# A change to a kernel

A Trainium2 kernel in raw Bass. Each change is traced through the code before it is run; then its result is given, and at the end why.

## The inputs

From the reference program:

~~~python
D_MODEL = 1024
BATCH = 1
SEQ = 512
DEPTH = 2
CHUNK = 64
SB_BLOCK = 128
EPS = 1e-6
GLA_HEADS = 4
GLA_HEAD_K = 64
GLA_HEAD_V = 128
GLA_DK = GLA_HEADS * GLA_HEAD_K
GLA_DV = GLA_HEADS * GLA_HEAD_V
GLA_GATE_RANK = 16
GLA_GATE_NORMALIZER = 16.0
SB_HEADS = 8
SB_HEAD_DIM = 64
SB_D = SB_HEADS * SB_HEAD_DIM
MIX_WIDTH = GLA_DV + SB_D
IN_WIDTH = 2 * GLA_DK + 2 * GLA_DV + GLA_GATE_RANK + 3 * SB_D
CONV_WIDTH = 31
D_FF = -(-8 * D_MODEL // (3 * 256)) * 256
N_EVEN = (DEPTH + 1) // 2
N_ODD = DEPTH // 2
N_MIXERS = 2
HEAD_DIM = 64
V_DIM = 2 * HEAD_DIM
N_HEADS = D_MODEL // V_DIM
QK_WIDTH = N_HEADS * 2 * HEAD_DIM
V_WIDTH = N_HEADS * V_DIM
ROT_DIM = HEAD_DIM // 4
ROPE_THETA = 500000.0
Q_BLOCK = 128
CONV_WIDTH_2 = 3
CONV_DIM = D_MODEL
D_FF_2 = 4 * D_MODEL
N_ATTN = (DEPTH + 1) // 2
N_CONV = DEPTH // 2
_drawn_inputs = setup_inputs
def setup_inputs(seed=0):
    out = dict(first_inputs(seed))
    for name, value in second_inputs(seed + 1).items():
        if name != "x":
            out[name + "_2"] = value
    return out
def setup_inputs(seed=0):
    import zlib
    import numpy as np
    out = dict(_drawn_inputs(seed))
    spreads = {}
    factors = {'hy_sb_q_norm': 4.013,
     'hy_sb_k_norm': 4.421,
     'attn_lambda_q2_2': 7.912,
     'attn_lambda_k2_2': 6.676,
     'attn_subln_g_2': 4.758,
     'norm_mixer_post_2': 3.661,
     'norm_mlp_pre_2': 3.684,
     'norm_mlp_post_2': 3.978,
     'attn_lambda_q1_2': 64.0,
     'attn_lambda_k1_2': 8.0}
    for name, (base, spread) in spreads.items():
        noise = np.random.default_rng([zlib.crc32(name.encode()), seed]).standard_normal(out[name].shape)
        drawn = base * np.exp(spread * noise) if base else spread * noise
        out[name] = __import__('jax').numpy.asarray(drawn.astype(out[name].dtype))
    for name, factor in factors.items():
        out[name] = (out[name] * factor).astype(out[name].dtype)
    return out
~~~

## The kernel

This version passes the check below. Parts that the changes do not touch are left out, as marked.

~~~python
from contextlib import ExitStack
import numpy as np
import concourse.bass as bass
from concourse import mybir
F32 = mybir.dt.float32
F32R = mybir.dt.float32r
ACT = mybir.ActivationFunctionType
ALU = mybir.AluOpType
AX = mybir.AxisListType
P = 128
T = 512
D = 1024
KB = D // P
TB = T // P
# ... lines 15 to 17 left out
RING = 4
PART = D // 2
WARM = 5
AHEAD = 2
TAPS = 31
SHIFTS = 4
GROUPS = (5, 5, 5, 5, 5, 5, 6, 7)
TAP_GROUPS = max(GROUPS)
TAPS_PE = SHIFTS * TAP_GROUPS
# ... lines 27 to 32 stand in the diff
PIVOT = 2
CENTERED = 5
FF_GROUPS = (8, 8, 6)
MLP_GROUPS = 4
SB_HEADS, DA_HEADS, GLA_HEADS = 8, 8, 4
SB_PAIRS = SB_HEADS // 2
# ... lines 39 to 41 left out
T_GV, T_GR, T_SV, T_SB, T_WO = 4, 8, 12, 16, 24
# ... lines 43 to 51 left out
T_SC = T_MLP0 + 64
# ... lines 53 to 78 left out
DO_ENDS = [q for q, (n, k) in enumerate(DO_UNITS) if k == KB - 1 or k == EARLY - 1 and n < KB - 1]
class Tile:
    def __init__(self, n, rounds=0):
        self.n, self.rounds = n, rounds
        self.slot = n % RING
    def plus(self, d):
        return Tile(self.n + d, self.rounds)
    @property
    def count(self):
        return self.rounds * RING + (self.n + 1)
    @property
    def loaded(self):
        return self.rounds * 16 + 16 * (self.n // RING + 1)
def build(nc, x_t, stream, w_glr, w_gate, vecs, consts, taps, out_t):
    with ExitStack() as ctx:
# ... lines 94 to 97 left out
        ps = ctx.enter_context(nc.psum_tensor("ps", [P, 8, 512], F32))
        flat = ps[:].rearrange("p b c -> p (b c)")
        h = sb("h", [P, KB, T])
        xh, xl = sb("xh", [P, KB, T], F32R), sb("xl", [P, KB, T], F32R)
# ... lines 102 to 104 left out
        yh, yl = sb("yh", [P, KB, T], F32R), sb("yl", [P, KB, T], F32R)
        raw = sb("raw", [P, RING, D])
        whi, wlo = sb("whi", [P, RING, D], F32R), sb("wlo", [P, RING, D], F32R)
# ... lines 108 to 113 left out
        rrow = sb("rrow", [P, T])
        lncol = sb("lncol", [P, TB])
        rcol = sb("rcol", [P, TB])
        nlam = sb("nlam", [P, 1])
        lamt = sb("lamt", [P, 2, 2])
        def cst(name, rows=slice(None), cols=None):
            a, n = _consts[name]
            return const[rows, a:a + (cols or n)]
# ... lines 122 to 129 left out
        def arena(**shapes):
            scope = ExitStack()
            with scope:
                return {k: scope.enter_context(nc.sbuf_tensor(k, [P] + list(v[:-1] if v[-1] is F32R else v),
                                                              F32R if v[-1] is F32R else F32))
                        for k, v in shapes.items()}
        A = {}
# ... lines 137 to 144 stand in the diff
                           sl=(2, 1280), sp=(2, 1280), spl=(2, 1280, F32R)))
            A.update(arena(_sraw=(2, T), _ssq=(2, T), _srr=(2, T), _sqn=(2, T), _vp=(TB, P), _pad2=(256,),
                           sph=(2, 1280, F32R)))
        A.update(arena(tg=(2, T), ts=(2, T), tu=(2, T), th=(2, T)))
        A.update(arena(t3=(2, T), ub=(2, T + PAD), u4=(3, SHIFTS, COPY), cv=(KB, T), mu=(T,), s1=(T,)))
        A.update(arena(dv=(TB, D), draw=(2, T), dsh=(2, T), dq=(2, 2, T), vh=(2, TB, P), ex=(2, 2, T),
                       da=(2, T), aT=(1280,), dot=(T,), nm=(2, 2), sm=(2, 2), rc=(2, 2),
                       r1=(2, 1)))
        A.update(arena(m=(KB, T), mr=(2, T), mh=(2, T), cb=(2, T), cc=(2, T), cx=(2, T), uc=(2, T + 2),
                       cy=(2, T)))
        loaded = [sem(f"weight_loaded{s}") for s in range(RING)]
        whi_ready = sem("whi_ready")
        wlo_ready = sem("wlo_ready")
        tile_done = sem("tile_done")
        evac_done = sem("evac_done")
        x_in = [sem(f"x_in{k}") for k in range(KB)]
        small_in = [sem(f"small_in{k}") for k in range(4)]
        part_in = [sem(f"part_in{j}") for j in range(RING)]
        xh_ready, x_ready = sem("xh_ready"), sem("x_ready")
# ... lines 164 to 167 left out
        ln_ready, rrow_ready, rcol_ready = sem("ln_ready"), sem("rrow_ready"), sem("rcol_ready")
        lncol_ready = sem("lncol_ready")
        h_added = sem("h_added")
        h_added_pool = sem("h_added_pool")
        h_summed = sem("h_summed")
        h_added_act = sem("h_added_act")
        post_t = sem("post_t")
        stored = sem("stored")
        S = {}
        def s(name):
# ... lines 178 to 184 stand in the diff
                  "sb_o sb_yh sb_yl "
                  "taps_in u4_in0 u4_in1 u4_in2 pw_t1 pw_t2 pw_sg pw_u pw_zero u4_act u4_pool cv_pe cv_chain cv_done piv_sum piv_mm piv_ready cen_ready cen_sq "
                  "ln_s1 ln_acc mean_mm mean_neg mean_sq ln_var cen_again ln_t ln_s "
                  "lam_p lam_s lam_e lam_ready "
                  "da_sh da_shs da_rc da_qn da_vh da_s da_max da_exp da_rcp da_r1 da_t da_a da_T da_aT da_o da_sq da_sum "
                  "da_ln da_rr da_ot do_part do_sum sc_u sc_y sc_zero").split():
# ... lines 191 to 201 left out
        ACC, at = {}, 0
# ... lines 203 to 213 left out
        def _(sp):
            for name in CREDITED:
                sp.sem_inc(s(name), CREDIT)
            pre = slice(_cols["pre"], _cols["pre"] + 64)
            sp.dma_start(vec[:, pre], vecs[:, pre]).then_inc(small_in[0], 16)
            def x_block(k):
                sp.dma_start(h[:, k], x_t[k * P:(k + 1) * P, :]).then_inc(x_in[k], 16)
            def first_part(k):
                j, c = k // 2, slice(k % 2 * PART, k % 2 * PART + PART)
                sp.dma_start(raw[:, j, c], stream[j, :, c]).then_inc(loaded[j] if k % 2 else part_in[j], 16)
# ... lines 224 to 233 stand in the diff
                sp.dma_start(raw[:, j], stream[bass.ds(r * RING + j, 1)].rearrange("a p c -> (a p) c"))\
                  .then_inc(loaded[j], 16)
            def spread(b):
                arrived = s(f"u4_in{b % 3}")
                sp.wait_ge(s("pw_u"), b + 1)
                if b >= 3:
                    sp.wait_ge(s("cv_pe"), 4 * (b - 2))
                for d in range(SHIFTS):
                    for i in range(4):
                        if b == KB - 1 and 4 * d + i >= LAST_SP:
                            continue
                        sp.dma_start(A["u4"][32 * d:32 * d + 32, b % 3, i], A["ub"][32 * i:32 * i + 32, b % 2, d:d + COPY])\
# ... lines 246 to 249 left out
            sp.wait_ge(tile_done, T_PW1)
# ... lines 251 to 263 left out
            for k in range(KB):
                if k in LAST_PE:
                    sp.wait_ge(h_added_act, LAST_PE.index(k) + 1)
                elif k in LAST_DVE:
                    sp.wait_ge(h_added, 8 * 3 + LAST_DVE.index(k) + 1)
                else:
                    sp.wait_ge(h_added_pool, LAST_POOL.index(k) + 1)
                sp.dma_start(out_t[k * P:(k + 1) * P, :], h[:, k]).then_inc(stored, 16)
            sp.wait_ge(stored, 16 * KB)
        @block.scalar
        def _(act):
            def split_hi(t):
                if t.n + RING >= NT:
                    return
                a = t.plus(RING)
                act.wait_ge(loaded[a.slot], a.loaded)
                act.wait_ge(tile_done, t.count)
                act.activation(whi[:, a.slot], raw[:, a.slot], ACT.Copy).then_inc(whi_ready, 1)
# ... lines 282 to 288 left out
            def pre_block(name, k):
                act.activation(xh[:, k], h[:, k], ACT.Copy, scale=col("pre", 8 * PRE[name] + k)).then_inc(xh_ready, 1)
                square_block(name, k, h[:, k])
            def inv_rms(name, n, preload=True, bank=4, out=None):
                if preload:
                    act.preload_act_table_set(LN_EXP)
                act.wait_ge(sum_ready, SUM[name] + 1)
                if SUM[name]:
                    act.wait_ge(rrow_ready, SUM[name])
                act.activation(lnb[:], ps[:, bank], ACT.Ln, scale=1.0 / n, bias=EPS).then_inc(ln_ready, 1)
                act.wait_ge(ln_ready, SUM[name] + 1)
                act.activation(rrow[:] if out is None else out, lnb[:], ACT.Exp, scale=-0.5).then_inc(rrow_ready, 1)
            def inv_rms_col(n, bank=5):
                act.wait_ge(colsum_ready, n)
                act.activation(lncol[:], ps[:, bank, 0:TB], ACT.Ln, scale=1.0 / D, bias=EPS).then_inc(lncol_ready, 1)
                act.wait_ge(lncol_ready, n)
                act.activation(rcol[:], lncol[:], ACT.Exp, scale=-0.5).then_inc(rcol_ready, 1)
            def down_tile(t, k, name):
                if name:
                    act.wait_ge(evac_done, t.count)
                    act.activation(xh[:, k], h[:, k], ACT.Copy, scale=col("pre", 8 * PRE[name] + k)).then_inc(xh_ready, 1)
                    split_hi(t)
                    square_block(name, k, h[:, k])
                else:
                    split_hi(t)
            def post_stage(which, name):
                for k in range(KB):
                    act.wait_ge(h_added, 8 * POST[which] + k + 1)
                    pre_block(name, k)
            act.preload_act_table_set(LN_EXP)
            def x_hi(k):
# ... lines 320 to 358 stand in the diff
                act.activation(A["sr"][:, j], A["sr"][:, j], ACT.Silu).then_inc(s("silu_r"), 1)
                split_hi(Tile(T_GR + j))
            for n in range(T_SV, T_SV + 2):
                split_hi(Tile(n))
            for hh in range(GLA_HEADS):
                act.wait_ge(s("go_ready"), hh + 1)
                if hh >= 2:
                    act.wait_ge(s("gsum_ready"), hh - 1)
                act.activation(A["gt"][:, (hh % 2) * T:(hh % 2 + 1) * T], ps[:, 4 + hh], ACT.Square)\
                   .then_inc(s("gsq_ready"), 1)
                if hh < 2:
                    split_hi(Tile(T_SV + 2 + hh))
            def gla_rms(hh):
# ... lines 372 to 374 left out
                act.activation(lnb[:], ps[:, 2 + hh % 2], ACT.Ln, scale=1.0 / P, bias=EPS).then_inc(s("gln_ready"), 1)
                act.wait_ge(s("gln_ready"), hh + 1)
                act.activation(A["S"][:, 2 * hh:2 * hh + 2].rearrange("p a j v -> p (a j v)"), lnb[:], ACT.Exp,
                               scale=-0.5).then_inc(s("grr_ready"), 1)
# ... lines 379 to 382 left out
            def rms_qk(p, c):
# ... lines 384 to 388 left out
                act.activation(lnb[:], ps[:, c], ACT.Ln, scale=1.0 / 64, bias=EPS).then_inc(s("sb_ln"), 1)
# ... lines 390 to 392 left out
                act.activation(A["srr"][:, c], lnb[:], ACT.Exp, scale=-0.5,
                               bias=float(-np.log(8.0)) if c == 0 else 0.0).then_inc(s("sb_rr"), 1)
            def soft_exp(p, hh):
                n, b = 2 * p + hh, 2 + 3 * hh
                act.wait_ge(s("sb_z"), n + 1)
                act.activation(A["sl"][:, hh], flat[:, b * 512:b * 512 + 1280], ACT.Abs).then_inc(s("sb_abs"), 1)
                act.wait_ge(s("sb_abs"), n + 1)
                act.activation(A["sl"][:, hh], A["sl"][:, hh], ACT.Exp, scale=-1.0).then_inc(s("sb_exp"), 1)
# ... lines 401 to 403 left out
            def soft_hi(p, hh):
                act.wait_ge(s("sb_sp"), 2 * p + hh + 1)
                act.activation(A["sph"][:, hh], A["sp"][:, hh], ACT.Copy).then_inc(s("sb_sph"), 1)
            def weights(p, hh):
                n, b = 2 * p + hh, 2 + 3 * hh
                act.wait_ge(s("sb_acc"), n + 1)
                act.activation(A["sl"][:, hh], flat[:, b * 512:b * 512 + 1280], ACT.Exp).then_inc(s("sb_w"), 1)
            def out_hi(p, hh):
                b, r = 0 if p < SB_PAIRS - 1 else 2 + 3 * hh, slice(64 * hh, 64 * hh + 64)
                act.wait_ge(s("sb_o"), 2 * p + hh + 1)
                act.activation(yh[r, 4 + p], ps[r, b], ACT.Copy).then_inc(s("sb_yh"), 1)
# ... lines 415 to 425 left out
            for hh in range(GLA_HEADS):
                act.wait_ge(s("gy_ready"), hh + 1)
                act.activation(yh[:, hh], A["gv"][:, hh], ACT.Copy).then_inc(yh_ready, 1)
# ... lines 429 to 453 left out
            def swiglu(f, t0, following):
                name = f"ff{f}"
                inv_rms(name, D)
                def up(g, i):
                    for u in (0, 1):
# ... lines 459 to 464 left out
                        act.activation(block_of(yh, i * 2 + u), A["th"][:, u],
                                       ACT.Copy).then_inc(yh_ready, 1)
# ... lines 467 to 499 left out
            for n in range(LAST_SP, LAST_SP + LAST_ACT):
                for d, i in (divmod(n, 4),):
                    act.activation(A["u4"][32 * d:32 * d + 32, (KB - 1) % 3, i],
                                   A["ub"][32 * i:32 * i + 32, (KB - 1) % 2, d:d + COPY], ACT.Copy).then_inc(s("u4_act"), 1)
# ... lines 504 to 508 left out
            act.activation(A["t3"][:, 1], ps[:, 7], ACT.Square, scale=1.0 / D).then_inc(s("mean_sq"), 1)
            act.wait_ge(s("ln_var"), 1)
            act.wait_ge(rrow_ready, SUM["lnvar"])
            act.activation(lnb[:], A["t3"][:, 0], ACT.Ln, bias=EPS).then_inc(ln_ready, 1)
            act.wait_ge(ln_ready, SUM["lnvar"] + 1)
            act.activation(rrow[:], lnb[:], ACT.Exp, scale=-0.5).then_inc(rrow_ready, 1)
            for k in range(KB):
# ... lines 516 to 521 left out
                act.activation(yh[:, k], A["u4"][:, 1, k % 2, 0:T], ACT.Copy).then_inc(yh_ready, 1)
# ... lines 523 to 526 left out
            for j in range(3):
                if j == 2:
                    act.wait_ge(s("lam_s"), 1)
                    act.activation(lamt[:, 1], ps[:, 2, 0:2], ACT.Exp).then_inc(s("lam_e"), 1)
# ... lines 531 to 535 left out
            def head_pair(i, before, fill):
# ... lines 537 to 543 left out
                def copy_T(e, u):
                    n, kv, at = 4 * e + u, (u + 1) * P, P * u * (u + 1) // 2
                    act.wait_ge(s("da_T"), i * 8 + (n + 1))
                    act.activation(A["aT"][:, at:at + kv], ps[:, 6, 0:kv], ACT.Copy).then_inc(s("da_aT"), 1)
# ... lines 548 to 550 left out
                def out_rms(done):
                    act.wait_ge(s("da_sum"), done)
                    act.activation(lnb[:], ps[:, 6], ACT.Ln, scale=1.0 / P, bias=EPS).then_inc(s("da_ln"), 1)
                    act.wait_ge(s("da_ln"), done + CREDIT)
                    act.activation(lnb[:], lnb[:], ACT.Exp, scale=-0.5).then_inc(s("da_rr"), 1)
# ... lines 556 to 639 left out
            def short_conv(i, done=0):
                for u in range(4):
# ... lines 642 to 645 left out
                    act.activation(block_of(yh, i * 4 + u), A["cy"][:, u % 2],
                                   ACT.Copy).then_inc(yh_ready, 1)
# ... lines 648 to 653 left out
            for n, k in enumerate(LAST_PE):
                act.wait_ge(h_summed, n + 1)
                act.activation(h[:, k], ps[:, LAST_BANK[k]], ACT.Copy).then_inc(h_added_act, 1)
        @block.vector
        def _(dve):
            def split_lo(t):
                if t.n + RING >= NT:
                    return
                a = t.plus(RING)
                dve.wait_ge(whi_ready, a.count)
                dve.tensor_tensor(wlo[:, a.slot], raw[:, a.slot], whi[:, a.slot].bitcast(F32), ALU.subtract)\
                   .then_inc(wlo_ready, 1)
            def pre_lo(name, k):
                dve.wait_ge(xh_ready, 8 * PRE[name] + k + 1)
                dve.scalar_tensor_tensor(xl[:, k], h[:, k], col("pre", 8 * PRE[name] + k), xh[:, k].bitcast(F32),
                                         ALU.mult, ALU.subtract).then_inc(x_ready, 1)
            def scaled(dst, t, bank):
                dve.wait_ge(tile_done, t.count)
                dve.tensor_tensor(dst, ps[:, bank], rrow[:], ALU.mult).then_inc(evac_done, 1)
# ... lines 673 to 696 left out
            def last_norm():
                a = 8 * POST["mlp1"]
                dve.wait_ge(rrow_ready, SUM["mlp1_post"] + 1)
                for k in range(KB):
                    t = ps[:, 6] if k in LAST_DVE else A["m"][:, k]
                    dve.scalar_tensor_tensor(t, A["m"][:, k], col("post", a + k), ps[:, 5], ALU.mult,
                                             ALU.mult).then_inc(post_t, 1)
                    if k in LAST_DVE:
# ... lines 705 to 723 stand in the diff
                    sq_sum("hyb", k - 1)
            sq_sum("hyb", KB - 1)
# ... lines 726 to 756 stand in the diff
            for j in range(4):
                scaled(A["sr"][:, j], Tile(T_GR + j), j)
                split_lo(Tile(T_GR + j))
            dve.wait_ge(s("dec_ready"), 1)
            for n in range(8):
                if n % 2 == 0:
# ... lines 763 to 767 left out
                        dve.tensor_copy(A["S"][:, n, j], upd).then_inc(s("state_ready"), 1)
                    else:
                        dve.wait_ge(s("state_ready"), 2 * (n - 1) + j + 1)
                        dve.scalar_tensor_tensor(A["S"][:, n, j], A["S"][:, n - 1, j], A["dec"][:, j, n:n + 1], upd,
                                                 ALU.mult, ALU.add).then_inc(s("state_ready"), 1)
# ... lines 773 to 775 left out
            for t in (2, 3, 0, 1):
                dve.tensor_scalar(A["sv"][:, t], ps[:, t], rcol[:, t:t + 1], None, ALU.mult).then_inc(evac_done, 1)
            split_lo(Tile(T_SB - 1))
            def gla_out(hh):
                dve.wait_ge(s("grr_ready"), hh + 1)
                dve.scalar_tensor_tensor(A["gv"][:, hh], ps[:, 4 + hh], col("gla"),
                                         A["S"][:, 2 * hh:2 * hh + 2].rearrange("p a j v -> p (a j v)"), ALU.mult,
                                         ALU.mult).then_inc(s("gt_ready"), 1)
                dve.wait_ge(s("gt_ready"), hh + 1)
                dve.wait_ge(s("silu_r"), 4)
                dve.tensor_tensor(A["gv"][:, hh], A["gv"][:, hh], A["sr"][:, hh], ALU.mult).then_inc(s("gy_ready"), 1)
# ... lines 787 to 797 left out
                dve.scalar_tensor_tensor(A["sp"][:, hh], flat[:, b * 512:b * 512 + 1280], 0.0, A["sl"][:, hh],
                                         ALU.max, ALU.add).then_inc(s("sb_sp"), 1)
            def soft_lo(p, hh):
                dve.wait_ge(s("sb_sph"), 2 * p + hh + 1)
                dve.tensor_tensor(A["spl"][:, hh], A["sp"][:, hh], A["sph"][:, hh].bitcast(F32), ALU.subtract)\
                   .then_inc(s("sb_spl"), 1)
# ... lines 804 to 818 left out
            for hh in range(GLA_HEADS):
                dve.wait_ge(yh_ready, hh + 1)
                dve.wait_ge(s("gy_ready"), hh + 1)
                dve.tensor_tensor(yl[:, hh], A["gv"][:, hh], yh[:, hh].bitcast(F32), ALU.subtract).then_inc(y_ready, 1)
# ... lines 823 to 895 left out
            def take_value(b):
                t = Tile(T_PW1 + 2 * b)
                dve.wait_ge(tile_done, t.count)
                dve.tensor_tensor(ps[:, t.slot], ps[:, t.slot], rrow[:], ALU.mult).then_inc(s("pw_t1"), 1)
                split_lo(t)
            def take_gate(b):
                t = Tile(T_PW1 + 2 * b + 1)
                dve.wait_ge(tile_done, t.count)
                dve.tensor_tensor(ps[:, t.slot], ps[:, t.slot], rrow[:], ALU.mult).then_inc(s("pw_t2"), 1)
# ... lines 905 to 1008 left out
            dve.tensor_scalar(A["mu"][:], ps[:, 7], -1.0 / D, None, ALU.mult).then_inc(s("mean_neg"), 1)
# ... lines 1010 to 1052 left out
            def rope(c, t, done, split=True):
# ... lines 1054 to 1062 left out
                dve.tensor_tensor(A["dsh"][:, c], A["dsh"][:, c], cst("sin"), ALU.mult).then_inc(s("da_shs"), 1)
# ... lines 1064 to 1167 left out
            def mlp(f, t0):
# ... lines 1169 to 1173 left out
                def up(g, i, ahead=0):
                    for j in range(4):
# ... lines 1176 to 1185 left out
                        dve.tensor_tensor(block_of(yl, i * 4 + j), A["mh"][:, j % 2],
                                          block_of(yh, i * 4 + j).bitcast(F32), ALU.subtract).then_inc(y_ready, 1)
# ... lines 1188 to 1209 left out
            def short_conv(i, ahead=0):
                for u in range(4):
                    tc, tx, tb = (Tile(T_SC + 3 * u + c, i * 3) for c in range(3))
# ... lines 1213 to 1232 left out
                    dve.wait_ge(evac_done, tb.count)
# ... lines 1234 to 1248 left out
        def _(pool):
# ... lines 1250 to 1278 left out
            def rotated(pair, e, c):
# ... lines 1280 to 1283 left out
                pool.tensor_tensor(A["dq"][:, e, c], A["draw"][:, c], cst("cos"), ALU.mult).then_inc(s("da_rc"), 1)
# ... lines 1285 to 1302 left out
        def _(pe):
            def passes(out, t_hi, t_lo, a_hi, a_lo, first, last, stationary_is_weight=True):
                w = ((t_hi, a_hi), (t_hi, a_lo), (t_lo, a_hi))
                for n, (wt, ac) in enumerate(w):
                    lhs, rhs = (wt, ac) if stationary_is_weight else (ac, wt)
                    mm = pe.matmul(out, lhs, rhs, start=first and n == 0, stop=last and n == 2)
                return mm
            def tile(t, bank, hi, lo, ready=None, base=0, blocks=KB, free=None):
                pe.wait_ge(wlo_ready, t.count)
                if free is None:
                    if t.n >= RING:
                        pe.wait_ge(evac_done, t.count - RING)
                else:
                    pe.wait_ge(evac_done, free)
                w_h = whi[:, t.slot].rearrange("p (k n) -> p k n", k=KB)
                w_l = wlo[:, t.slot].rearrange("p (k n) -> p k n", k=KB)
                for k in range(blocks):
                    if ready is not None:
                        pe.wait_ge(ready, base + (k + 1))
                    mm = passes(ps[:, bank], w_h[:, k], w_l[:, k], hi[:, k], lo[:, k], k == 0, k == blocks - 1)
                mm.then_inc(tile_done, 1)
            def part(t, bank, hi, lo, blocks, free=None, ready=None, base=0):
                if blocks[0] == 0:
                    pe.wait_ge(wlo_ready, t.count)
                    if free is not None:
                        pe.wait_ge(evac_done, free)
                w_h = whi[:, t.slot].rearrange("p (k n) -> p k n", k=KB)
                w_l = wlo[:, t.slot].rearrange("p (k n) -> p k n", k=KB)
                for k in blocks:
                    if ready is not None:
                        pe.wait_ge(ready, base + (k + 1))
                    mm = passes(ps[:, bank], w_h[:, k], w_l[:, k], hi[:, k], lo[:, k], k == 0, k == KB - 1)
                if blocks[-1] == KB - 1:
                    mm.then_inc(tile_done, 1)
            def wide(t, j, rows, cols, bank=0, free=None):
                pe.wait_ge(wlo_ready, t.count)
# ... lines 1339 to 1345 stand in the diff
                        kk = j * rows + k
                        mm = passes(ps[:, bank + tb, 0:cols], w_h[:, k], w_l[:, k], xh[:, kk, tok], xl[:, kk, tok],
                                    kk == 0, kk == KB - 1, stationary_is_weight=False)
                mm.then_inc(tile_done, 1)
            def row_sum(name, bank=4):
                if name in BY_PE:
                    pe.wait_ge(acc_ready, ACC[name] + KB - 1)
                    pe.matmul(ps[:, bank], cst("ones"), acc[:], start=True, stop=False)
                    pe.wait_ge(sq_ready, (SUM[name] - (SUM[name] > 3) + 1) * KB)
                    mm = pe.matmul(ps[:, bank], cst("ones"), sq[:, 1], start=False, stop=True)
                else:
                    pe.wait_ge(acc_ready, ACC[name] + ADDS[name])
                    mm = pe.matmul(ps[:, bank], cst("ones"), acc[:], start=True, stop=True)
                mm.then_inc(sum_ready, 1)
            def col_sum(name, bank=5):
                last_by_pe = name in BY_PE
                pe.wait_ge(acc_ready, ACC[name] + (KB - 1 if last_by_pe else ADDS[name]))
                if last_by_pe:
                    pe.wait_ge(sq_ready, (SUM[name] - (SUM[name] > 3) + 1) * KB)
                for tb in range(TB):
                    tok = slice(tb * P, (tb + 1) * P)
                    mm = pe.matmul(ps[:, bank, tb:tb + 1], acc[:, tok], cst("ones", cols=1), start=True,
                                   stop=not last_by_pe)
                    if last_by_pe:
                        mm = pe.matmul(ps[:, bank, tb:tb + 1], sq[:, 1, tok], cst("ones", cols=1), start=False, stop=True)
                mm.then_inc(colsum_ready, 1)
# ... lines 1372 to 1374 left out
            def first_round(t0, tiles, hi, lo, hi_ready, ready, base, name=None, tail=0):
                if name:
                    keep_clock(15)
                pe.wait_ge(wlo_ready, t0.plus(tiles - 1).count)
                pe.wait_ge(evac_done, t0.count - 1)
                w_h = [whi[:, j].rearrange("p (k n) -> p k n", k=KB) for j in range(tiles)]
                w_l = [wlo[:, j].rearrange("p (k n) -> p k n", k=KB) for j in range(tiles)]
# ... lines 1382 to 1386 left out
                for j in range(tiles):
                    pe.matmul(ps[:, j], w_h[j][:, 0], lo[:, 0], start=False, stop=False)
                for k in range(1, KB - 1 - tail):
                    pe.wait_ge(ready, base + (k + 1))
                    for j in range(tiles):
                        passes(ps[:, j], w_h[j][:, k], w_l[j][:, k], hi[:, k], lo[:, k], False, False)
                for j in range(tiles):
                    for k in range(KB - 1 - tail, KB):
                        if j == 0:
                            pe.wait_ge(ready, base + (k + 1))
                        mm = passes(ps[:, j], w_h[j][:, k], w_l[j][:, k], hi[:, k], lo[:, k], False, k == KB - 1)
# ... lines 1398 to 1427 stand in the diff
            for n in range(WARM):
# ... lines 1429 to 1467 stand in the diff
            for tb in range(TB):
                for c in range(2):
                    tok = slice(64 * c, 64 * c + 64)
                    for j in range(2):
                        u = 2 * tb + j
                        for e in range(2):
                            hd = 2 * j + e
                            mm = pe.matmul(ps[64 * e:64 * e + 64, 4 + 2 * c + u // 4, (u % 4) * P:(u % 4 + 1) * P],
                                           A["gk"][tok, tb, hd * 64:hd * 64 + 64], A["gv"][tok, tb, hd * P:(hd + 1) * P],
# ... lines 1477 to 1482 left out
            for j in range(2):
                for n in range(8):
                    tok = slice(n * 64, n * 64 + 64)
# ... lines 1486 to 1507 left out
            def qk_sum(p, c):
                pe.wait_ge(s("sb_sq"), 2 * p + c + 1)
                pe.matmul(ps[:, c], cst("blk64"), A["ssq"][:, c], start=True, stop=True).then_inc(s("sb_sum"), 1)
            def scores(p):
# ... lines 1512 to 1514 left out
                else:
                    pe.wait_ge(s("gt_ready"), GLA_HEADS)
                    pe.wait_ge(s("gln_ready"), GLA_HEADS)
                    pe.wait_ge(s("exact_ready"), 1)
# ... lines 1519 to 1524 left out
                for hh in (0, 1):
                    for kb in range(TB):
                        a = (2 + 3 * hh) * 512 + start_of[kb]
                        mm = pe.matmul(flat[:, a:a + P], cst_r("ident"), cst_r("neg_sb"), start=False, stop=True,
                                       skip_group_check=True)
                    mm.then_inc(s("sb_z"), 1)
            def accumulate(p, hh):
                b = 2 + 3 * hh
                pe.wait_ge(s("sb_spl"), 2 * p + hh + 1)
                for kb in range(TB):
                    a = b * 512 + start_of[kb]
                    for k2 in range(kb, TB):
                        off, w2 = (k2 - kb) * P, 512 - k2 * P
                        for part_of_sp in (A["sph"][:, hh], A["spl"][:, hh]):
                            mm = pe.matmul(flat[:, a + off:a + off + w2], cst_r("negtri" if k2 == kb else "negones"),
                                      part_of_sp[:, start_of[k2]:start_of[k2] + w2], start=False, stop=True,
                                      skip_group_check=True)
# ... lines 1542 to 1636 left out
            for n in range(1, 2 * KB):
                tile(Tile(T_PW1 + n), n % RING, xh, xl)
                if n == 9:
                    pe.wait_ge(s("piv_sum"), 1)
                    pe.matmul(ps[:, 7], cst("ones"), A["s1"][:], start=True, stop=True).then_inc(s("piv_mm"), 1)
# ... lines 1642 to 1651 left out
            pe.matmul(ps[:, 7], cst("ones"), A["cv"][:, KB - 1], start=False, stop=True).then_inc(s("mean_mm"), 1)
            pe.wait_ge(s("cen_sq"), KB)
            pe.matmul(ps[:, 4], cst("ones"), sq[:, (KB - 1) % 2], start=False, stop=True).then_inc(sum_ready, 1)
# ... lines 1655 to 1660 left out
            for j in range(4):
                if j == 2:
                    pe.wait_ge(evac_done, T_DV)
                    pe.wait_ge(s("lam_p"), 1)
                    pe.matmul(ps[:, 2, 0:2], cst("ones"), lamt[:, 0], start=True, stop=True).then_inc(s("lam_s"), 1)
# ... lines 1666 to 1668 left out
                pe.wait_ge(x_ready, 8 * PRE["da"] + 2 * j + 2)
# ... lines 1670 to 1675 left out
            def out_units(q0, q1):
                for q in range(q0, q1):
                    t, (n, k) = Tile(T_DO + q // 8), DO_UNITS[q]
                    late = q >= LATE
                    bank = (2, 3, 0, 1)[n % 4] if late else n % 2
                    if q % 8 == 0:
                        pe.wait_ge(wlo_ready, t.count)
# ... lines 1683 to 1695 left out
                    last = q in DO_ENDS
# ... lines 1697 to 1701 left out
            def head_pair(i, before, fill):
# ... lines 1703 to 1740 left out
                def norm_sum(done):
                    pe.wait_ge(s("da_sq"), done)
                    pe.matmul(ps[:, 6], cst("ones"), sq[:, 0], start=True, stop=True).then_inc(s("da_sum"), 1)
# ... lines 1744 to 1806 left out
            def result(k):
                pe.wait_ge(post_t, 8 * POST["mlp1"] + k + 1)
                pe.matmul(ps[:, LAST_BANK[k]], cst("ident"), A["m"][:, k], start=False, stop=True).then_inc(h_summed, 1)
# ... lines 1810 to 1819 left out
def _narrow(w, k0, n):
    rows = w[k0:k0 + D, n * P:(n + 1) * P]
    if rows.shape[0] < D:
        rows = np.concatenate([rows, np.zeros((D - rows.shape[0], P), rows.dtype)])
    return rows.reshape(KB, P, P).transpose(1, 0, 2).reshape(P, D)
# ... lines 1825 to 1834 left out
    tiles = [np.concatenate(parts[4 * j:4 * j + 4], axis=1) for j in range(RING)]
# ... lines 1836 to 1842 left out
        out, at = [], 0
# ... lines 1844 to 1878 left out
    def put(name, v, at=0):
# ... lines 1880 to 1909 left out
def _constants():
# ... lines 1911 to 1913 left out
        at, n = _consts[name]
# ... lines 1915 to 1926 left out
    inv = 500000.0 ** (-np.arange(0, 16, 2, dtype=np.float32) / np.float32(16))
    ang = (np.arange(T, dtype=np.float32)[:, None] * inv[None, :].astype(np.float32)).astype(np.float32)
    cos, sin = np.ones((64, T), np.float32), np.zeros((64, T), np.float32)
    cos[:half] = cos[half:16] = np.cos(ang).T
    sin[:half], sin[half:16] = -np.sin(ang).T, np.sin(ang).T
    put("cos", np.tile(cos, (2, 1)))
    put("sin", np.tile(sin, (2, 1)))
    return f
def kernel(**inputs):
    import concourse.bacc as bacc
# ... lines 1937 to 1948 stand in the diff
    }
    nc = bacc.Bacc("TRN2", target_bir_lowering=False, num_devices=1)
    args = [nc.dram_tensor(n, v.shape, mybir.dt.from_np(v.dtype), kind="ExternalInput").ap() for n, v in arrays.items()]
    out_t = nc.dram_tensor("out_t", (D, T), F32, kind="ExternalOutput").ap()
    build(nc, *args, out_t)
    got = run_bass_kernel_spmd(nc, [arrays], core_ids=[0]).results[0]["out_t"]
    return np.ascontiguousarray(np.asarray(got).T)[None]
~~~

## The check

Each version is built for the chip and then run in the instruction-level simulator with its race detector on. The run must end, and the outputs must be finite and agree with the reference within bounds. A version can fail by a data race, a semaphore race, a deadlock, NaN or inf, wrong values, a read of memory that it has not written, or a refusal by the build. The simulator fills memory that was never written with NaN and refuses most reads of bytes that still belong to an earlier tile.

## Change 1, to the kernel above

~~~diff
--- before.py
+++ after.py
@@ -27,6 +27,8 @@
 OWN = tuple(TAPS - SHIFTS * g for g in GROUPS)
 OWN_AT = tuple(sum(OWN[:b]) for b in range(len(OWN) + 1))
 PAD = TAPS - 1
+RANK = 16
+KEYS = 256
 COPY = T + SHIFTS * (TAP_GROUPS - 1)
 TAPW = SHIFTS * TAP_GROUPS * 32
 LAST_SP, LAST_ACT = 6, 7
@@ -137,8 +139,8 @@
         hyb = ExitStack()
         with hyb:
             A["sv"] = sb("sv", [P, TB, T], F32, hyb)
-            A.update(arena(glr=(T,), wg2=(256,), la=(TB, 256), gk=(TB, 256), gq=(2, T), wgl=(D, F32R),
-                           gv=(TB, T), sr=(4, T), gt=(D,), dec=(2, 8), wgr=(D,), wgh=(D, F32R)))
+            A.update(arena(glr=(P,), glt=(P,), _p0=(256,), wg2=(256,), la=(TB, 256), gk=(TB, 256), gq=(2, T), wgr=(KB * RANK,),
+                           _p1=(D - KB * RANK,), gv=(TB, T), sr=(4, T), gt=(D,), dec=(2, 8)))
             A.update(arena(_glr=(T,), _wg2=(256,), _la=(TB, 256), _gk=(TB, 256), _gq=(2, T), _wgl=(D,),
                            _gv=(TB, T), _sr=(4, T), _gt=(D,), _dec=(2, 8), S=(8, 2, P)))
             A.update(arena(sraw=(2, T), ssq=(2, T), srr=(2, T), sqn=(2, T), vp=(TB, P), _pad=(256,),
@@ -178,7 +180,7 @@
             if name not in S:
                 S[name] = sem(name)
             return S[name]
-        for n in ("exact_ready sb_sph sb_spl wglr_in wglr_hi wglr_lo glr_done glr_evac warm warm_done first_hi first_lo gq_done gate_x gate_abs gate_exp gate_ln la_ready suf_ready "
+        for n in ("exact_ready sb_sph sb_spl wglr_in wglr_hi wglr_lo q_hi q_lo glt_ready glr_done glr_evac warm warm_done first_hi first_lo gq_done gate_x gate_abs gate_exp gate_ln la_ready suf_ready "
                   "kd_ready kend_ready dec_ready upd_ready state_ready go_ready gsq_ready gsum_ready "
                   "gln_ready grr_ready gt_ready gy_ready silu_r "
                   "sb_sq sb_sum sb_ln sb_rr sb_qn sb_vp sb_z sb_abs sb_exp sb_ln2 sb_sp sb_acc sb_w "
@@ -224,10 +226,10 @@
             for k in range(KB):
                 x_block(k)
                 first_part(k)
-                if k == 3:
+                if k == 0:
                     sp.dma_start(A["wgr"][:], w_glr).then_inc(s("wglr_in"), 16)
             sp.dma_start(const[:], consts).then_inc(small_in[1], 16)
-            sp.dma_start(A["wg2"][0:17, :], w_gate).then_inc(small_in[2], 16)
+            sp.dma_start(A["wg2"][:], w_gate).then_inc(small_in[2], 16)
             sp.dma_start(vec[:, 64:], vecs[:, 64:]).then_inc(small_in[3], 16)
             def load(r, j):
                 sp.wait_ge(wlo_ready, r * RING + (j + 1 - RING))
@@ -320,39 +322,43 @@
                 act.wait_ge(x_in[k], 16)
                 act.activation(xh[:, k], h[:, k], ACT.Copy, scale=col("pre", k)).then_inc(xh_ready, 1)
             def first_hi(k):
-                j, c = k // 2, slice(k % 2 * PART, k % 2 * PART + PART)
+                j, c = k // 2, slice(k % 2 * PART + KEYS, k % 2 * PART + PART)
                 act.wait_ge(loaded[j] if k % 2 else part_in[j], 16)
-                act.activation(whi[:, j, c], raw[:, j, c], ACT.Copy).then_inc(whi_ready if k % 2 else s("first_hi"), 1)
+                act.activation(whi[:, j, c], raw[:, j, c], ACT.Copy).then_inc(s("q_hi"), 1)
+                act.activation(yh[:, k, 0:KEYS], raw[:, j, c.start - KEYS:c.start], ACT.Copy)\
+                   .then_inc(whi_ready if k % 2 else s("first_hi"), 1)
             act.wait_ge(small_in[0], 16)
             for k in range(KB):
                 x_hi(k)
                 first_hi(k)
-                if k == 3:
+                if k == 0:
                     act.wait_ge(s("wglr_in"), 16)
-                    act.activation(A["wgh"][:], A["wgr"][:], ACT.Copy).then_inc(s("wglr_hi"), 1)
+                    act.activation(yh[:, :, KEYS:KEYS + RANK], A["wgr"][:].rearrange("p (k n) -> p k n", k=KB), ACT.Copy)\
+                       .then_inc(s("wglr_hi"), 1)
                 if k:
                     square_block("hyb", k - 1, h[:, k - 1])
             square_block("hyb", KB - 1, h[:, KB - 1])
             split_hi(Tile(0))
             split_hi(Tile(1))
-            inv_rms("hyb", D, preload=False)
-            inv_rms_col(1)
+            inv_rms("hyb", D, preload=False, bank=6)
+            inv_rms_col(1, bank=7)
             split_hi(Tile(2))
             act.wait_ge(small_in[1], 16)
             act.activation(exact[:], const[:, 0:NEXACT], ACT.Copy).then_inc(s("exact_ready"), 1)
             split_hi(Tile(3))
             act.wait_ge(small_in[3], 16)
+            split_hi(Tile(T_GV))
             act.wait_ge(s("gate_x"), 1)
-            act.activation(A["gt"][:], flat[:, 6 * 512:8 * 512], ACT.Abs).then_inc(s("gate_abs"), 1)
+            act.activation(A["gt"][:], flat[:, 0:2 * 512], ACT.Abs).then_inc(s("gate_abs"), 1)
             act.wait_ge(s("gate_abs"), 1)
             act.activation(A["gt"][:], A["gt"][:], ACT.Exp, scale=-1.0).then_inc(s("gate_exp"), 1)
             act.wait_ge(s("gate_exp"), 1)
             act.activation(A["gt"][:], A["gt"][:], ACT.Ln, bias=1.0).then_inc(s("gate_ln"), 1)
-            for n in range(T_GV, T_GR):
+            for n in range(T_GV + 1, T_GR):
                 split_hi(Tile(n))
             act.wait_ge(s("suf_ready"), 1)
-            act.activation(A["gt"][:], flat[:, 4 * 512:6 * 512], ACT.Exp, scale=1.0 / 16).then_inc(s("kd_ready"), 1)
-            act.activation(A["dec"][:], ps[:, 6, 0:16].rearrange("p (j n) -> p j n", j=2), ACT.Exp,
+            act.activation(A["gt"][:], flat[:, 2 * 512:4 * 512], ACT.Exp, scale=1.0 / 16).then_inc(s("kd_ready"), 1)
+            act.activation(A["dec"][:], ps[:, 1, 0:16].rearrange("p (j n) -> p j n", j=2), ACT.Exp,
                            scale=1.0 / 16).then_inc(s("dec_ready"), 1)
             for j in range(4):
                 act.wait_ge(evac_done, T_GR + j + 1)
@@ -705,19 +711,22 @@
                         dve.wait_ge(post_t, a + k + 1)
                         dve.tensor_tensor(h[:, k], t, h[:, k], ALU.add).then_inc(h_added, 1)
             dve.memset(acc[:], 0.0).then_inc(s("warm"), 1)
-            dve.memset(A["glr"][0:32, :], 1.0).then_inc(s("glr_evac"), 1)
+            dve.memset(A["glt"][:], 1.0).then_inc(s("glt_ready"), 1)
             def first_lo(k):
-                j, c = k // 2, slice(k % 2 * PART, k % 2 * PART + PART)
+                j, c = k // 2, slice(k % 2 * PART + KEYS, k % 2 * PART + PART)
+                dve.wait_ge(s("q_hi"), k + 1)
+                dve.tensor_tensor(wlo[:, j, c], raw[:, j, c], whi[:, j, c].bitcast(F32), ALU.subtract)\
+                   .then_inc(s("q_lo"), 1)
                 dve.wait_ge(whi_ready if k % 2 else s("first_hi"), j + 1)
-                dve.tensor_tensor(wlo[:, j, c], raw[:, j, c], whi[:, j, c].bitcast(F32), ALU.subtract)\
-                   .then_inc(wlo_ready if k % 2 else s("first_lo"), 1)
+                dve.tensor_tensor(yl[:, k, 0:KEYS], raw[:, j, c.start - KEYS:c.start], yh[:, k, 0:KEYS].bitcast(F32),
+                                  ALU.subtract).then_inc(wlo_ready if k % 2 else s("first_lo"), 1)
             for k in range(KB):
                 pre_lo("hyb", k)
                 first_lo(k)
-                if k == 3:
+                if k == 0:
                     dve.wait_ge(s("wglr_hi"), 1)
-                    dve.tensor_tensor(A["wgl"][:], A["wgr"][:], A["wgh"][:].bitcast(F32), ALU.subtract)\
-                       .then_inc(s("wglr_lo"), 1)
+                    dve.tensor_tensor(yl[:, :, KEYS:KEYS + RANK], A["wgr"][:].rearrange("p (k n) -> p k n", k=KB),
+                                      yh[:, :, KEYS:KEYS + RANK].bitcast(F32), ALU.subtract).then_inc(s("wglr_lo"), 1)
                 if k == 2:
                     dve.wait_ge(s("warm_done"), 1)
                 if k >= 2:
@@ -726,31 +735,35 @@
             split_lo(Tile(0))
             split_lo(Tile(1))
             dve.wait_ge(rrow_ready, 1)
-            dve.wait_ge(s("glr_done"), 1)
-            dve.wait_ge(s("glr_evac"), 1)
-            dve.tensor_tensor(A["glr"][0:16, :], ps[0:16, 6], rrow[0:16, :], ALU.mult).then_inc(s("glr_evac"), 1)
-            split_lo(Tile(2))
             dve.wait_ge(s("gq_done"), 1)
             for j in range(2):
-                dve.scalar_tensor_tensor(A["gq"][:, j], ps[:, 2 + j], 64 ** -0.5, rrow[:], ALU.mult, ALU.mult)\
+                dve.scalar_tensor_tensor(A["gq"][:, j], ps[:, 4 + j], 64 ** -0.5, rrow[:], ALU.mult, ALU.mult)\
                    .then_inc(evac_done, 1)
             dve.wait_ge(rcol_ready, 1)
             dve.wait_ge(tile_done, T_GV)
+            dve.wait_ge(s("glt_ready"), 1)
             for t in range(TB):
-                last = dve.tensor_scalar(A["gk"][:, t], ps[:, t // 2, (t % 2) * 256:(t % 2 + 1) * 256],
-                                         rcol[:, t:t + 1], None, ALU.mult)
+                last = dve.tensor_scalar(A["glt"][:, 32 * t:32 * t + RANK], ps[:, t, KEYS:KEYS + RANK], rcol[:, t:t + 1],
+                                         None, ALU.mult)
+            last.then_inc(s("glt_ready"), 1)
+            for t in range(TB):
+                last = dve.tensor_scalar(A["gk"][:, t], ps[:, t, 0:KEYS], rcol[:, t:t + 1], None, ALU.mult)
                 if t % 2:
                     last.then_inc(evac_done, 1)
+            split_lo(Tile(2))
             split_lo(Tile(3))
+            dve.wait_ge(s("glr_done"), 1)
+            dve.tensor_copy(A["glr"][:], ps[:, 2, 0:P]).then_inc(s("glr_evac"), 1)
+            split_lo(Tile(T_GV))
             dve.wait_ge(small_in[3], 16)
             dve.wait_ge(s("gate_ln"), 1)
-            dve.scalar_tensor_tensor(A["la"][:].rearrange("p t k -> p (t k)"), flat[:, 6 * 512:8 * 512], 0.0,
+            dve.scalar_tensor_tensor(A["la"][:].rearrange("p t k -> p (t k)"), flat[:, 0:2 * 512], 0.0,
                                      A["gt"][:], ALU.min, ALU.subtract).then_inc(s("la_ready"), 1)
-            for n in range(T_GV, T_GR):
+            for n in range(T_GV + 1, T_GR):
                 split_lo(Tile(n))
             dve.wait_ge(tile_done, T_GR)
             for t in range(TB):
-                dve.tensor_scalar(A["gv"][:, t], ps[:, t], rcol[:, t:t + 1], None, ALU.mult).then_inc(evac_done, 1)
+                dve.tensor_scalar(A["gv"][:, t], ps[:, 4 + t], rcol[:, t:t + 1], None, ALU.mult).then_inc(evac_done, 1)
             dve.wait_ge(s("kd_ready"), 1)
             gkf = A["gk"][:].rearrange("p t k -> p (t k)")
             dve.tensor_tensor(gkf, gkf, A["gt"][:], ALU.mult).then_inc(s("kend_ready"), 1)
@@ -1339,7 +1352,7 @@
                 w_h = whi[:, t.slot].rearrange("p (k n) -> p k n", k=rows)
                 w_l = wlo[:, t.slot].rearrange("p (k n) -> p k n", k=rows)
                 for tb in range(TB) if free is None else (2, 3, 0, 1):
-                    if free is not None:
+                    if free is not None and free[tb]:
                         pe.wait_ge(evac_done, free[tb])
                     tok = slice(tb * P, (tb + 1) * P)
                     for k in range(rows):
@@ -1398,30 +1411,18 @@
                     mm.then_inc(tile_done, 1)
                     if name and j == 1:
                         row_sum(name)
-            g_h = A["wgh"][:].rearrange("p (k n) -> p k n", k=KB)
-            g_l = A["wgl"][:].rearrange("p (k n) -> p k n", k=KB)
-            def gate_rank(k):
-                mm = passes(ps[:, 6], g_h[:, k], g_l[:, k], xh[:, k], xl[:, k], k == 0, k == KB - 1)
-                if k == KB - 1:
-                    mm.then_inc(s("glr_done"), 1)
-            def part_ready(k):
-                pe.wait_ge(wlo_ready if k % 2 else s("first_lo"), k // 2 + 1)
-                pe.wait_ge(x_ready, k + 1)
             def gla_q(k):
                 for j in range(2):
                     c = slice(k % 2 * PART + 256 + j * P, k % 2 * PART + 256 + j * P + P)
-                    mm = passes(ps[:, 2 + j], whi[:, k // 2, c], wlo[:, k // 2, c], xh[:, k], xl[:, k], k == 0, k == KB - 1)
+                    mm = passes(ps[:, 4 + j], whi[:, k // 2, c], wlo[:, k // 2, c], xh[:, k], xl[:, k], k == 0, k == KB - 1)
                 if k == KB - 1:
                     mm.then_inc(s("gq_done"), 1)
             def gla_k(k):
-                c = slice(k % 2 * PART, k % 2 * PART + 256)
-                w_h, w_l = whi[:, k // 2, c], wlo[:, k // 2, c]
+                w_h, w_l = yh[:, k, 0:KEYS + RANK], yl[:, k, 0:KEYS + RANK]
                 for tb in range(TB):
                     tok = slice(tb * P, (tb + 1) * P)
-                    out = ps[:, tb // 2, (tb % 2) * 256:(tb % 2 + 1) * 256]
-                    for n, (ac, wt) in enumerate(((xh, w_h), (xl, w_h), (xh, w_l))):
-                        mm = pe.matmul(out, ac[:, k, tok], wt, start=k == 0 and n == 0 and tb % 2 == 0,
-                                       stop=k == KB - 1 and n == 2, skip_group_check=True)
+                    mm = passes(ps[:, tb, 0:KEYS + RANK], w_h, w_l, xh[:, k, tok], xl[:, k, tok], k == 0, k == KB - 1,
+                                stationary_is_weight=False)
                 if k % 2:
                     mm.then_inc(tile_done, 1)
             pe.wait_ge(s("warm"), 1)
@@ -1429,39 +1430,47 @@
                 mm = pe.matmul(ps[:, 7, 0:256], acc[:, 0:P], acc[:, 0:256], start=True, stop=True)
             mm.then_inc(s("warm_done"), 1)
             for k in range(KB):
-                part_ready(k)
-                if k == 4:
-                    pe.wait_ge(s("wglr_lo"), 1)
-                    for k0 in range(4):
-                        gate_rank(k0)
-                if k >= 4:
-                    gate_rank(k)
+                pe.wait_ge(s("q_lo"), k + 1)
+                pe.wait_ge(x_ready, k + 1)
                 if k == 6:
                     pe.wait_ge(small_in[1], 16)
-                    row_sum("hyb")
-                    col_sum("hyb")
+                    row_sum("hyb", bank=6)
+                    col_sum("hyb", bank=7)
                 gla_q(k)
+                pe.wait_ge(wlo_ready if k % 2 else s("first_lo"), k // 2 + 1)
+                if k == 0:
+                    pe.wait_ge(s("wglr_lo"), 1)
                 gla_k(k)
-            pe.wait_ge(s("glr_evac"), 2)
+            pe.wait_ge(ln_ready, 1)
+            pe.wait_ge(lncol_ready, 1)
+            wide(Tile(T_GV), 0, 2, 512, bank=4, free=(1, 2, None, None))
+            pe.wait_ge(s("glt_ready"), 2)
+            pe.wait_ge(evac_done, T_GV)
+            pe.transpose(ps[:, 2, 0:P], A["glt"][:], cst("ident")).then_inc(s("glr_done"), 1)
+            wide(Tile(T_GV + 1), 1, 2, 512, bank=4)
+            pe.wait_ge(s("glr_evac"), 1)
             pe.wait_ge(small_in[2], 16)
             for tb in range(TB):
-                mm = pe.matmul(ps[:, 6 + tb // 2, (tb % 2) * 256:(tb % 2 + 1) * 256], A["glr"][0:17, tb * P:(tb + 1) * P],
-                               A["wg2"][0:17, :], start=True, stop=True)
+                r = slice(32 * tb, 32 * tb + RANK + 1)
+                mm = pe.matmul(ps[:, tb % 2, (tb // 2) * 256:(tb // 2 + 1) * 256], A["glr"][r, :], A["wg2"][r, :],
+                               start=True, stop=True)
             mm.then_inc(s("gate_x"), 1)
-            for j in range(4):
-                wide(Tile(T_GV + j), j, 2, 512, free=(3, 4, 1, 2) if j == 0 else None)
+            for j in range(2, 4):
+                wide(Tile(T_GV + j), j, 2, 512, bank=4)
             pe.wait_ge(s("la_ready"), 1)
             pe.wait_ge(rcol_ready, 1)
             pe.wait_ge(rrow_ready, 1)
             for tb in range(TB):
-                pe.matmul(ps[:, 4 + tb // 2, (tb % 2) * 256:(tb % 2 + 1) * 256], cst("later64"), A["la"][:, tb],
+                pe.matmul(ps[:, 2 + tb // 2, (tb % 2) * 256:(tb % 2 + 1) * 256], cst("later64"), A["la"][:, tb],
                           start=True, stop=True)
             for j in range(2):
                 for tb in range(TB):
-                    mm = pe.matmul(ps[:, 6, j * 8 + 2 * tb:j * 8 + 2 * tb + 2], A["la"][:, tb, j * P:(j + 1) * P],
+                    mm = pe.matmul(ps[:, 1, j * 8 + 2 * tb:j * 8 + 2 * tb + 2], A["la"][:, tb, j * P:(j + 1) * P],
                                    cst("chunk"), start=True, stop=True)
             mm.then_inc(s("suf_ready"), 1)
             for j in range(4):
+                if j == 1:
+                    pe.wait_ge(s("dec_ready"), 1)
                 tile(Tile(T_GR + j), j, xh, xl)
             pe.wait_ge(s("kend_ready"), 1)
             pe.wait_ge(s("dec_ready"), 1)
@@ -1937,12 +1946,12 @@
     from concourse.bass_utils import run_bass_kernel_spmd
     a = {k: np.asarray(v) for k, v in inputs.items()}
     w_in = a["hy_w_in"][0]
-    glr = np.concatenate([w_in[:, 1536:1552], np.zeros((D, P - 16), w_in.dtype)], axis=1)
+    gate = np.concatenate([a["hy_w_gate2"][0], a["hy_b_gate"], np.zeros((32 - RANK - 1, KEYS), w_in.dtype)], axis=0)
     arrays = {
         "x_t": np.ascontiguousarray(a["x"][0].T),
         "stream": _stream(a),
-        "w_glr": np.ascontiguousarray(_narrow(glr, 0, 0)),
-        "w_gate": np.ascontiguousarray(np.concatenate([a["hy_w_gate2"][0], a["hy_b_gate"]], axis=0)),
+        "w_glr": np.ascontiguousarray(w_in[:, 1536:1536 + RANK].reshape(KB, P, RANK).transpose(1, 0, 2).reshape(P, -1)),
+        "w_gate": np.ascontiguousarray(np.tile(gate, (TB, 1))),
         "vecs": _vectors(a),
         "consts": _constants(),
         "taps": _taps(a),
~~~

### Trace

1. Hunks in order.
- Constants: adds RANK = 16 and KEYS = 256.
- Arena: `glr` shrinks to 128 columns; `glt`, `_p0` and `_p1` are new; `wgr` becomes 128 columns; `wgl` and `wgh` go.
- Semaphores: adds `q_hi`, `q_lo`, `glt_ready`.
- SP: `w_glr` loads at k == 0; `w_gate` fills all 128 partitions of `wg2`.
- ACT: key halves and gate-rank weights go to `yh`; norms read banks 6 and 7; gate reads flat 0:1024; decays read banks 2, 3 and 1.
- DVE: matching low parts in `yl`; `glt` evacuation, `glr` copy, `la` from flat 0:1024; `gv` from banks 4 to 7.
- PE `wide`: `free[tb]` may be None.
- PE first round: q in banks 4, 5; keys and gate rank together in banks 0 to 3; transpose in bank 2; gate matmuls in banks 0, 1; suffix sums in 2, 3; chunk sums in 1.
- Host: compact `w_glr`; `w_gate` padded to 32 rows and tiled four times.

2. Arena. The front now has glr 128 + glt 128 + _p0 256 = 512, the size of `_glr=(T,)`. Then wgr 128 + _p1 896 = 1024, the size of `_wgl=(D,)`. So `gv`, `sr`, `gt`, `dec` stay aligned with the mirror arena, and `S` begins after `_dec`. `S` overlays none of the new names.

3. First-round split. For k = 0, c is 256:512 of `raw[:,0]`; ACT writes `whi` there and increments `q_hi`, then copies columns 0:256 to `yh[:,0,0:256]` and increments `first_hi`. For k = 1, c is 768:1024 and the key copy increments `whi_ready` to 1. DVE waits `q_hi >= k+1`, then the key semaphore at j+1. For k = 7 that is 8 and 4. DVE increments `wlo_ready` only after its key subtraction, so SP may reload `raw` only after all four reads. The pairing holds.

4. Gate-rank weights. ACT writes `yh[:, :, 256:272]` after `wglr_in`, DVE writes `yl` after `wglr_hi`, and PE at k == 0 waits `wglr_lo` before `gla_k(0)`. Every column 0:272 read by `gla_k` has a writer. Could the later gated values overwrite `yh` too soon? They follow `gy_ready`, far after `tile_done` 4.

5. First-round banks. `gla_k` writes 272 fp32 = 1088 bytes in each of banks 0 to 3, with its own group per bank; q uses 4 and 5; row sum 6; column sum 7. Warm matmuls in bank 7 precede on the same PE queue, and the Trainium skill says matmuls start and complete in program order. The old shared-bank key groups are gone.

6. `wide(Tile(T_GV), 0, 2, 512, bank=4, free=(1, 2, None, None))`. Order is tb = 2, 3, 0, 1, so banks 6, 7, 4, 5. Banks 6 and 7 were read by the two Ln instructions; PE waits `ln_ready` 1 and `lncol_ready` 1 first. Bank 4 waits `evac_done` 1 and bank 5 waits 2, which are the two `gq` evacuations. Closed on both kinds of reader.

7. Transpose. `glt` is memset to 1.0 (`glt_ready` 1); DVE waits that, writes columns 32t to 32t+15, and reaches 2 on the last. PE waits 2 and `evac_done` 4, which covers the last key reads of banks 0 to 3. After the transpose, partition 32t+r holds rank r of token block t, and row 32t+16 is ones. `wg2` rows 32t:32t+17 hold the weights and bias, since 16 + 1 + 15 = 32 rows are tiled four times. Operands start at 0, 32, 64, 96, which are legal. `ident` has arrived by the k == 6 wait on `small_in[1]`.

8. Can the waits close a cycle? PE needs `wlo_ready` 5 for T_GV and 6 for the next; DVE issues `split_lo` 0 and 1 before the evacuations. DVE then does `split_lo` 2 and 3, needing `tile_done` 3 and 4 on ACT's side. ACT's `split_hi(Tile(T_GV))` needs `tile_done` 5, given by the first wide, before `gate_x`. DVE's `split_lo(Tile(T_GV))` follows the `glr` copy. `gate_x`, `gate_ln`, `la_ready` then follow in a line. No cycle appears.

9. Gate layout. PE writes `ps[:, tb % 2, (tb // 2) * 256:(tb // 2 + 1) * 256]`. Flat offsets: tb 0 at 0; tb 1 at 512; tb 2 at 256; tb 3 at 768. The removed line used `6 + tb // 2` and `(tb % 2) * 256`, giving 0, 256, 512, 768. Does a reader undo the new order? ACT takes `flat[:, 0:2 * 512]` straight into `gt`, and DVE takes `flat[:, 0:2 * 512]` with `gt` into `A["la"][:].rearrange("p t k -> p (t k)")`. Neither permutes. So la[:,0] is block 0, la[:,1] is block 2, la[:,2] is block 1, la[:,3] is block 3.

10. Consumers of `la`. The suffix matmul uses `A["la"][:, tb]` and writes `2 + tb // 2`, half `tb % 2`, natural order. ACT reads flat 1024:2048 into `gt`, and DVE multiplies `gkf` by it. `gk[:, t]` was filled from `ps[:, t]`, token block t. Hence keys of tokens 128 to 255 get decays of tokens 256 to 383, and the reverse. Chunk sums at `j * 8 + 2 * tb` use `la[:, tb]` too, so dec columns 2, 3 and 4, 5 are exchanged. The host tile is the same for every block, so it cannot compensate. Values stay finite and wrong.

11. Is there a bank conflict as well? K = 17 at partitions 0 and 64 gives different row tiles, and tb 0 and tb 2 both write bank 0; tb 1 and 3 both write bank 1. The Trainium skill's PSUM page says different row tiles may not write one bank at once, and reports a collision error. It also says matmuls complete in program order, but does not make that a guard here. This is a possible second fault, dependent on overlap and on whether the PE-against-PE case is modelled.

12. Remaining banks. Chunk sums reuse bank 1 after `la_ready`. `tile(Tile(T_GR))` writes bank 0, already read by then. At j == 1 PE waits `dec_ready`, which ACT gives after reading banks 2, 3 and then 1. State updates in banks 4 to 7 wait `kend_ready`, which DVE gives after the four `gv` evacuations.

13. Ranking. The swap of blocks 1 and 2 in `la` happens on every schedule and reaches the states through keys and decays. The row-tile overlap is only possible and would surface as a bank conflict. The arithmetic elsewhere keeps near-fp32 precision, so exchanged decays should exceed the bounds. The forecast is finite wrong values.

Verdict before the run: it gives wrong values (chance of passing: 6 in 100).

### Result

The version failed with a data race.

~~~text
PsumBankConflict: PSUM bank conflict (core 0): PE WRITE(ps) and the earlier PE WRITE(ps) both use PSUM bank 0, partitions 0-31, and nothing orders them: the earlier instruction is PE instruction #204 and engine PE is only synchronized with PE instructions through #179. PSUM collision: two Tensor Engine matmuls from different row tiles (stationary operands at SBUF partitions 0 and 64, tiling mode 32x128) write the same PSUM bank quadrant (partitions 0-127 and 0-127) without ordering. The PE array runs different row tiles of one tiling mode concurrently; on trn2 this is NRT error 1004 (PSUM_COLLISION) at 4 or more fp32 columns per matmul and silently wrong sums at 1-2 columns.
Prior Instruction I-6671 :  PE Matmult wait:S[small_in2]>=16 out=[dt.float32@ps_set:[[4096, 128], [1, 256]]] in=[dt.float32@wg2_set:[[256, 17], [1, 256]], dt.float32@glr_set:[[128, 17], [1, 128]]] start_tensor_calc=True stop_tensor_calc=True tile_size=(32, 128) tile_position=(0, 0) 
Current Instruction I-6673 :  PE Matmult out=[dt.float32@ps_set+256:[[4096, 128], [1, 256]]] in=[dt.float32@wg2_set+16384:[[256, 17], [1, 256]], dt.float32@glr_set+8192:[[128, 17], [1, 128]]] start_tensor_calc=True stop_tensor_calc=True tile_size=(32, 128) tile_position=(64, 0) 
~~~

## Trying a fix

Step 11 found it: I-6671 (tb 0, partition 0) and I-6673 (tb 2, partition 64) are row tiles both writing bank 0 unordered; tb 1 and 3 repeat it in bank 1. One bank per block cures both, and natural-order readers also mend the swap of steps 9 and 10.

~~~diff
--- before.py
+++ after.py
@@ -350,5 +350,6 @@
             split_hi(Tile(T_GV))
             act.wait_ge(s("gate_x"), 1)
-            act.activation(A["gt"][:], flat[:, 0:2 * 512], ACT.Abs).then_inc(s("gate_abs"), 1)
+            act.activation(A["gt"][:].rearrange("p (t k) -> p t k", t=TB), ps[:, 0:TB, 0:KEYS], ACT.Abs)\
+               .then_inc(s("gate_abs"), 1)
             act.wait_ge(s("gate_abs"), 1)
             act.activation(A["gt"][:], A["gt"][:], ACT.Exp, scale=-1.0).then_inc(s("gate_exp"), 1)
@@ -758,6 +759,7 @@
             dve.wait_ge(small_in[3], 16)
             dve.wait_ge(s("gate_ln"), 1)
-            dve.scalar_tensor_tensor(A["la"][:].rearrange("p t k -> p (t k)"), flat[:, 0:2 * 512], 0.0,
-                                     A["gt"][:], ALU.min, ALU.subtract).then_inc(s("la_ready"), 1)
+            dve.scalar_tensor_tensor(A["la"][:], ps[:, 0:TB, 0:KEYS], 0.0,
+                                     A["gt"][:].rearrange("p (t k) -> p t k", t=TB), ALU.min,
+                                     ALU.subtract).then_inc(s("la_ready"), 1)
             for n in range(T_GV + 1, T_GR):
                 split_lo(Tile(n))
@@ -1453,6 +1455,5 @@
             for tb in range(TB):
                 r = slice(32 * tb, 32 * tb + RANK + 1)
-                mm = pe.matmul(ps[:, tb % 2, (tb // 2) * 256:(tb // 2 + 1) * 256], A["glr"][r, :], A["wg2"][r, :],
-                               start=True, stop=True)
+                mm = pe.matmul(ps[:, tb, 0:KEYS], A["glr"][r, :], A["wg2"][r, :], start=True, stop=True)
             mm.then_inc(s("gate_x"), 1)
             for j in range(2, 4):
~~~

Each row tile now has its own bank. Banks 0 to 3 are free: `evac_done` 4 covers the keys, `glr_evac` covers the transpose in bank 2. The suffix sums reuse banks 2 and 3 only after `la_ready`, which follows both gate readers. Token order is natural, so decays match keys. No count changes. The remaining risks are refusal of the strided PSUM operands and a later fault that the stop concealed. Chance of passing: 85 in 100.

The patched version passed the check.

The run confirms that the three hunks together pass, not on a chip; no run tested the reader hunks or the mended swap alone. The patch cures the fault: every row tile writes a bank of its own. It adds no wait and keeps the whole change, giving up only the packing: the gate outputs half fill four banks instead of filling two.

## Why change 1 failed

The deciding rule is on the Trainium skill's PSUM page: different row tiles may not write one bank × quadrant at the same time, and disjoint columns do not help. The only waits stand before the loop. In the kernel before the change all four gate matmuls used rows 0:17, one row tile, so sharing a bank was sound there. A chip would be harmed too: by that page such writes raise a collision error.

The trace in hindsight. Step 11 found the exact pair, but called it "a possible second fault, dependent on overlap", and step 13 ranked it below wrong values. It rightly did not take the program order of matmuls as a guard. Yet the TensorE page of the Trainium skill says that matmuls in distinct row groups run concurrently, starting about 4 ns apart, so overlap was to be expected. The check also counts an unordered conflict of this kind as a race. The fault should have ranked first, since it is met at the gate matmuls, before any output is compared.

Steps 9 and 10 hold by arithmetic: flat offsets 0, 512, 256, 768 exchange blocks 1 and 2 in `la`. No run showed that second fault, as the conflict stopped the failing version first. The patched version lacks it, because block tb goes to bank tb and both readers take `ps[:, 0:TB, 0:KEYS]` in that order.

To carry over. When a change moves small-K matmul operands to partitions 32i, list the row tile and the PSUM bank of each output: two row tiles of one tiling mode on one bank × quadrant with no ordering between them are a collision, even in different columns. When it also reorders the outputs, recompute the flat offset that each reader takes.
